# A change to a kernel

A Trainium2 kernel in Tile for eight cores. Each change is traced through the code before it is run; then its result is given, and at the end why.

## The inputs

From the reference program:

~~~python
D_MODEL = 2048
BATCH = 1
SEQ = 1024
DEPTH = 1
MEM_LEN = 256
EPS = 1e-6
Q_BLOCK = 128
NEG_BIG = 1e9
MLA_HEADS = 8
MLA_NOPE = 128
MLA_ROPE = 64
MLA_V = 128
MLA_Q_RANK = 512
MLA_KV_RANK = 512
ROPE_THETA = 10000.0
NSA_HEADS = 4
NSA_DK = 192
NSA_DV = 128
CMP_LEN = 32
CMP_STRIDE = 16
SLC_LEN = 64
SLC_TOPN = 16
WIN = 512
MEM_HEADS = 4
MEM_DH = 128
MLA_WIDTH = MLA_HEADS * MLA_V
NSA_WIDTH = NSA_HEADS * NSA_DV
MEM_WIDTH = MEM_HEADS * MEM_DH
MIX_WIDTH = MLA_WIDTH + NSA_WIDTH + MEM_WIDTH
IN_SPLITS = (
    MLA_Q_RANK, MLA_KV_RANK, MLA_ROPE, MLA_WIDTH,
    NSA_HEADS * NSA_DK, NSA_DK, NSA_DV, NSA_DK, NSA_DV,
    NSA_DK, NSA_DV, 3 * NSA_HEADS, NSA_WIDTH,
    MEM_WIDTH, MEM_WIDTH,
)
D_IN = sum(IN_SPLITS)
kernel_name = "hybrid_mla_nsa_memory_block"
_drawn_inputs = setup_float32
def setup_float32(seed: int = 0) -> dict:
    key = jax.random.key(0)
    ks = jax.random.split(key, 20)
    def nrm(k, shape, scale):
        return jax.random.normal(k, shape, jnp.float32) * scale
    def gain(k, shape):
        return 1.0 + 0.01 * jax.random.normal(k, shape, jnp.float32)
    return {
        "x": nrm(ks[0], (BATCH, SEQ, D_MODEL), 1.0),
        "mem": nrm(ks[1], (BATCH, MEM_LEN, D_MODEL), 1.0),
        "norm_g": gain(ks[2], (DEPTH, D_MODEL)),
        "w_in": nrm(ks[3], (DEPTH, D_MODEL, D_IN), D_MODEL ** -0.5),
        "q_norm_g": gain(ks[4], (DEPTH, MLA_Q_RANK)),
        "w_uq": nrm(ks[5], (DEPTH, MLA_Q_RANK, MLA_HEADS * (MLA_NOPE + MLA_ROPE)), MLA_Q_RANK ** -0.5),
        "kv_norm_g": gain(ks[6], (DEPTH, MLA_KV_RANK)),
        "w_ukv": nrm(ks[7], (DEPTH, MLA_KV_RANK, MLA_HEADS * (MLA_NOPE + MLA_V)), MLA_KV_RANK ** -0.5),
        "cmp_pe_k": nrm(ks[8], (DEPTH, CMP_LEN, NSA_DK), 0.02),
        "cmp_pe_v": nrm(ks[9], (DEPTH, CMP_LEN, NSA_DV), 0.02),
        "cmp_w1k": nrm(ks[10], (DEPTH, CMP_LEN * NSA_DK, NSA_DK), (CMP_LEN * NSA_DK) ** -0.5),
        "cmp_w2k": nrm(ks[11], (DEPTH, NSA_DK, NSA_DK), NSA_DK ** -0.5),
        "cmp_w1v": nrm(ks[12], (DEPTH, CMP_LEN * NSA_DV, NSA_DV), (CMP_LEN * NSA_DV) ** -0.5),
        "cmp_w2v": nrm(ks[13], (DEPTH, NSA_DV, NSA_DV), NSA_DV ** -0.5),
        "mem_norm_g": gain(ks[14], (DEPTH, D_MODEL)),
        "w_mem_kv": nrm(ks[15], (DEPTH, D_MODEL, 2 * MEM_WIDTH), D_MODEL ** -0.5),
        "w_out": nrm(ks[16], (DEPTH, MIX_WIDTH, D_MODEL), MIX_WIDTH ** -0.5),
        "final_norm_g": gain(ks[17], (D_MODEL,)),
    }
def setup_float32(seed=0):
    import zlib
    import numpy as np
    out = dict(_drawn_inputs(seed))
    spreads = {}
    factors = {'norm_g': 8.0,
     'q_norm_g': 8.0,
     'kv_norm_g': 8.0,
     'cmp_pe_k': 8.0,
     'cmp_pe_v': 64.0,
     'cmp_w1k': 4.211,
     'cmp_w2k': 4.26,
     'mem_norm_g': 8.0,
     'final_norm_g': 31.896}
    for name, (base, spread) in spreads.items():
        noise = np.random.default_rng([zlib.crc32(name.encode()), seed]).standard_normal(out[name].shape)
        drawn = base * np.exp(spread * noise) if base else spread * noise
        out[name] = __import__('jax').numpy.asarray(drawn.astype(out[name].dtype))
    for name, factor in factors.items():
        out[name] = (out[name] * factor).astype(out[name].dtype)
    return out
def setup_inputs():
    return {k: jnp.asarray(v).astype(jnp.bfloat16) for k, v in setup_float32(0).items()}
~~~

## The kernel

This version passes the check below. Parts that the changes do not touch are left out, as marked.

~~~python
import numpy as np
import ml_dtypes
from contextlib import ExitStack
import concourse.bass as bass
import concourse.tile as tile
from concourse import mybir
from concourse.libnrt import PhysicalAddress, get_dma_mask_from_physical, logical_to_physical_core_id
from concourse.kernels.custom_comms.mesh import (
    tile_mesh_allgather_device,
    tile_mesh_alltoall_device,
)
F32 = mybir.dt.float32
F16 = mybir.dt.float16
BF16 = mybir.dt.bfloat16
ACT = mybir.ActivationFunctionType
ALU = mybir.AluOpType
AX = mybir.AxisListType
NEG = -1e30
GROUPS = [list(range(8))]
ALL = ("core_a", "core_b", "hbm")
OFF_LORA, OFF_KR, OFF_ZMLA, OFF_QN, OFF_KV = 0, 1024, 1088, 2112, 2880
OFF_G, OFF_ZN, OFF_QM, OFF_ZM = 3840, 3852, 4364, 4876
def input_shard_spec():
    return {
        "x": (None, ("core_a", "core_b"), None),
        "mem": (None, ALL, None),
        "w_mem_kv": (None, None, ALL),
        "cmp_w1k": (None, ALL, None),
        "cmp_w1v": (None, ALL, None),
        "cmp_pe_k": (None, ALL, None),
        "cmp_pe_v": (None, ALL, None),
        "w_uq": (None, None, ALL),
        "w_ukv": (None, None, ALL),
    }
def _tables():
    i = np.arange(128)[:, None]
    msk = np.zeros((2, 128, 1024), np.float32)
    vld = np.zeros((2, 128, 4), np.float32)
    for par in range(2):
# ... lines 40 to 44 left out
        for j in range(4):
            t = 2 * j * 128 + tt
            n = np.arange(128)[None]
            msk[par, :, 512 + 128 * j : 640 + 128 * j] = np.where((16 * n + 31 <= t) & (n < 63), 0, NEG)
            vld[par, :, j] = (t[:, 0] >= 31).astype(np.float32)
    dmask = np.where(np.arange(128)[None] <= i, 0, NEG)
    sl = 2.0 ** (-8.0 * np.arange(1, 5) / 4)
    ali = np.zeros((4, 1152), np.float32)
    for h in range(4):
        ali[h, :1024] = sl[h] * np.arange(1024)
        ali[h, 1024:1087] = sl[h] * (np.arange(63) * 16 + 15.5)
    pos = np.arange(1024, dtype=np.float32)
    inv = 10000.0 ** (-np.arange(0, 64, 2, dtype=np.float32) / 64)
# ... lines 58 to 61 left out
    return dict(
        msk=msk.astype(bf), vld=vld, dmask=dmask.astype(bf), ali=ali.astype(np.float16),
        cs=cs.astype(np.float16), id16=np.eye(128, dtype=np.float16), idbf=np.eye(128).astype(bf),
    )
ARRIVAL = (1, 2, 4, 5, 6, 3, 7)
def gather_to_rank0(tc, every, mine, stream, groups):
    sem_of = {r: i for i, g in enumerate(groups) for r in g}
    with tc.collective(replica_groups=GROUPS, shared_outs=[every[:]], sems=len(groups), stream=stream) as cc:
        for arm in tc.SwitchCoreId([mybir.EngineType.Pool], n=256):
            node, base = arm.node_id_4, arm.logical - arm.logical % 8
            phys = [logical_to_physical_core_id(base + r, node, trn_type="TRN2") for r in range(8)]
            me = arm.pa.phys
            if arm.logical == base:
                cc.wait_entry_barrier(synchronizes=[every[:]])
                for i, g in enumerate(groups):
                    inc = sum(bin(get_dma_mask_from_physical(phys[r], me)).count("1") for r in g)
                    cc.wait_inc(cc.sems[i], inc, acquire=[every[:, r - 1, :] for r in g])
            else:
                r = arm.logical - base
                pa = PhysicalAddress.from_phys(phys[0], node_id=node)
                cc.remote_dma(
                    every[:, r - 1, :], mine, remote_sem=cc.sems[sem_of[r]], pid=pa.pnc,
                    routing_id=pa.rid, dma_engine_mask=get_dma_mask_from_physical(me, phys[0]),
                )
def kernel(tc, ins, outs):
    ET = mybir.EngineType
    with tc.manual_schedule(engines={ET.PE, ET.DVE, ET.Activation, ET.SP}):
        _body(tc, ins, outs)
def _body(tc, ins, outs):
    nc = tc.nc
    out = outs[0]
    PE, DVE, SC, PL, SP = nc.tensor, nc.vector, nc.scalar, nc.gpsimd, nc.sync
    T = {k: nc.inline_tensor(v, name=f"tab_{k}") for k, v in _tables().items()}
    pid = nc.partition_id()
    par = pid % 2
    hd = pid // 2
    wv = ins["w_in"][0].rearrange("(p k) c -> p k c", k=16)
    NS = 192.0 ** -0.5
    es = ExitStack()
    with es:
        cst = es.enter_context(tc.tile_pool(name="cst", bufs=1))
        wk = es.enter_context(tc.tile_pool(name="wk", bufs=2))
        psA = es.enter_context(tc.tile_pool(name="psA", bufs=2, space=bass.MemoryType.PSUM))
        psT = es.enter_context(tc.tile_pool(name="psT", bufs=2, space=bass.MemoryType.PSUM))
        psC = es.enter_context(tc.tile_pool(name="psC", bufs=2, space=bass.MemoryType.PSUM))
        def A():
            return psA.tile([128, 1024], F32, name="A", tag="A")
        def TF():
            return psT.tile([128, 512], F32, name="T", tag="T")
        def CT():
            flip[0] ^= 1
            return TF() if flip[0] else C()
        flip = [0]
        def TT():
            return TF()[:].bitcast(F16)
        def C():
            return psC.tile([128, 512], F32, name="C", tag="C")
        mhalf = cst.tile([128, 16], F32, name="mhalf")
        PL.memset(mhalf[:], -0.5)
        st1c = tc.tile_pool(name="st1", bufs=1, side="right")
        s1 = st1c.__enter__()
        atc = tc.tile_pool(name="at", bufs=1)
        at = atc.__enter__()
        e0c = tc.tile_pool(name="e0", bufs=1)
        e0 = e0c.__enter__()
        xs = e0.tile([128, 2048], BF16, name="xs")
        for h in range(2):
            SP.dma_start(xs[:, h * 1024 : h * 1024 + 1024], ins["x"][0, bass.ds(par * 128, 128), h * 1024 : h * 1024 + 1024])
        id16 = cst.tile([128, 128], F16, name="id16")
        SC.dma_start(id16[:], T["id16"][:])
        gx = cst.tile([128, 16], BF16, name="gx")
        SC.dma_start(gx[:], ins["norm_g"][0].rearrange("(p k) -> p k", k=16))
        gm = cst.tile([128, 16], BF16, name="gm")
        SC.dma_start(gm[:], ins["mem_norm_g"][0].rearrange("(p k) -> p k", k=16))
        xT = s1.tile([128, 4, 8, 16, 32], F16, name="xT")
        memT = s1.tile([128, 8, 16, 32], F16, name="memT")
        xts = e0.tile([128, 4, 16, 32], F16, name="xts")
        mts = s1.tile([128, 16, 32], F16, name="mts")
        mt0 = e0.tile([128, 16, 32], F16, name="mt0")
        ms = e0.tile([32, 2048], BF16, name="ms")
        wA = e0.tile([128, 16, 128], BF16, name="wA")
        wB = e0.tile([128, 16, 128], BF16, name="wB")
        wC = s1.tile([128, 16, 128], BF16, name="wC")
        wD = s1.tile([128, 16, 256], BF16, name="wD")
        wE = s1.tile([128, 16, 128], BF16, name="wE")
        wF = s1.tile([128, 16, 128], BF16, name="wF")
        wG = s1.tile([128, 16, 128], BF16, name="wG")
        wmk = s1.tile([128, 16, 128], BF16, name="wmk")
        is67 = (pid + 2) // 8
        is7 = (pid + 1) // 8
        oa = hd * 320 + par * 192 - is67 * 512 - is7 * 512 + OFF_KV
        ob = hd * 320 + par * 192 - is67 * 256 - is7 * (512 + 2304) + (OFF_KV + 64)
        oa = nc.s_assert_within(oa, 0, 5324)
        ob = nc.s_assert_within(ob, 0, 5324)
        SP.dma_start(ms[:], ins["mem"][0])
        SP.dma_start(wB[:, :, 0:64], wv[:, :, bass.ds(oa, 64)])
        SP.dma_start(wB[:, :, 64:128], wv[:, :, bass.ds(ob, 64)])
        def after(i, on):
            tc.add_manual_dep(
                i.ins, on.ins.name,
                mybir.DependencyInfo(mybir.DependencyClass.Sync, mybir.DependencyReason.DATA),
                reason="keeps the transfer this starts behind the exchange queued before it",
            )
        def load(dst, src, on):
            after(SP.dma_start(dst, src), on)
        def rstd_diag(src, p, nm):
            j1 = e0.tile([128, 1024], BF16, name="j1", tag="j1", bufs=1)
            j2 = e0.tile([128, 1024], BF16, name="j2", tag="j2", bufs=1)
            sa = cst.tile([128, 1], F32, name=f"sa{nm}")
            sb = cst.tile([128, 1], F32, name=f"sb{nm}")
            DVE.scalar_tensor_tensor(j2[0:p, :], src[:, 0:1024], 1.0, src[:, 0:1024], ALU.mult, ALU.mult, accum_out=sb[0:p, :])
            SC.activation(j1[0:p, :], src[:, 1024:2048], ACT.Square, accum_out=sa[0:p, :])
            DVE.tensor_scalar(sa[0:p, :], sa[0:p, :], sb[0:p, :], 2048e-6, ALU.add, ALU.add)
            r = cst.tile([128, 1], F32, name=f"r{nm}")
            PL.tensor_tensor(r[0:p, :], sa[0:p, :], mhalf[0:p, 0:1], ALU.pow)
            dg = cst.tile([128, 128], F16, name=f"dg{nm}")
            DVE.tensor_scalar(dg[0:p, 0:p], id16[0:p, 0:p], r[0:p, :], 2048.0 ** 0.5, ALU.mult, ALU.mult)
            return dg
        gxf = cst.tile([128, 16], F32, name="gxf")
        gmf = cst.tile([128, 16], F32, name="gmf")
# ... lines 182 to 187 left out
        def ev_dve(q, k0, k1):
            DVE.tensor_tensor(
                xts[:, :, 4 * q + k0 : 4 * q + k1, :],
                px[q][:, k0 * 128 : k1 * 128].rearrange("p (k c i) -> p c k i", c=4, i=32),
                gxf[:, 4 * q + k0 : 4 * q + k1].unsqueeze(1).unsqueeze(3).to_broadcast([128, 4, k1 - k0, 32]),
                ALU.mult,
            )
        def ev_act(q, k):
            SC.activation(xts[:, :, 4 * q + k, :], px[q][:, k * 128 : k * 128 + 128].rearrange("p (c i) -> p c i", c=4), ACT.Copy, scale=gxf[:, 4 * q + k : 4 * q + k + 1])
# ... lines 197 to 200 left out
        ev_dve(3, 0, 4)
        with tc.collective(replica_groups=GROUPS, shared_outs=[xT[:]], sems=4, stream="x") as cc:
            incs = [
                cc.remote_dma_broadcast_einops(
                    xT[:, c].rearrange("p r k i -> p r (k i)"), xts[:, c].rearrange("p k i -> p (k i)"),
                    remote_sem=cc.sems[c], repeat="R p f -> S p R f",
                )
                for c in range(4)
            ]
            for c in range(4):
                cc.wait_inc(cc.sems[c], incs[c], acquire=[xT[:, c]])
        dgm = rstd_diag(ms[:], 32, "m")
        DVE.tensor_copy(gmf[:], gm[:])
        msv = ms[:].rearrange("p (d k) -> p d k", k=16)
        cmm = C()
        for k in range(16):
            i = PE.matmul(cmm[:, k * 32 : k * 32 + 32], msv[:, :, k], dgm[0:32, 0:32], start=True, stop=True)
            if k == 0:
                load(wA[:], wv[:, :, bass.ds(pid * 128 + OFF_LORA, 128)], i)
        DVE.tensor_copy(mt0[:].rearrange("p k i -> p (k i)"), cmm[:])
        warm = TF()
        for k in range(18):
            PE.matmul(warm[:, 0:256], wB[:, 0, :], xs[:, 0:256], start=True, stop=True)
        w1kA = at.tile([128, 4, 192], BF16, name="w1kA")
        w1kB = at.tile([128, 2, 192], BF16, name="w1kB")
        w1v = at.tile([128, 4, 128], BF16, name="w1v")
        w1k = ins["cmp_w1k"][0].rearrange("(l d) c -> d l c", d=192)
        peA = at.tile([128, 4], BF16, name="peA")
        peB = at.tile([128, 2], BF16, name="peB")
        peV = at.tile([128, 4], BF16, name="peV")
        pk = ins["cmp_pe_k"][0].rearrange("l d -> d l")
        w2k0 = at.tile([128, 192], BF16, name="w2k0")
        w2k1 = at.tile([128, 192], BF16, name="w2k1")
        w2v = at.tile([128, 128], BF16, name="w2v")
        PL.memset(w2k1[0:64, :], 0.0)
        msk = at.tile([128, 1024], BF16, name="msk")
        vld = at.tile([128, 4], F32, name="vld")
        dmask = at.tile([128, 128], BF16, name="dmask")
        idbf = at.tile([128, 128], BF16, name="idbf")
        cs = at.tile([128, 1024], F16, name="cs")
        ali = T["ali"]
        ksB = at.tile([65, 1024], F16, name="ksB")
        kwB = at.tile([65, 1024], F16, name="kwB")
        kcmB = at.tile([65, 128], F16, name="kcmB")
        wuq_r = at.tile([128, 4, 192], BF16, name="wuq_r")
        wukv_r = at.tile([128, 4, 256], BF16, name="wukv_r")
        gqk = at.tile([128, 8], BF16, name="gqk")
        q1n = at.tile([128, 512], F16, name="q1n")
        q2n = at.tile([65, 512], F16, name="q2n")
        g4 = at.tile([128, 512], F16, name="g4")
        qm = at.tile([128, 512], F16, name="qm")
        SC.dma_start(idbf[:], T["idbf"][:])
        SC.dma_start(dmask[:], T["dmask"][:])
        SC.dma_start(vld[:], T["vld"][:].rearrange("a p c -> p a c")[:, bass.ds(par, 1), :].rearrange("p a c -> p (a c)"))
        SC.dma_start(peA[:], pk[0:128])
        SC.dma_start(peB[0:64], pk[128:192, 0:2])
        SC.dma_start(peB[64:128], pk[128:192, 2:4])
        SC.dma_start(peV[:], ins["cmp_pe_v"][0].rearrange("l d -> d l"))
        SC.dma_start(ksB[64:65, :], ali[bass.ds(hd, 1), 0:1024])
        SC.dma_start(kwB[64:65, :], ali[bass.ds(hd, 1), 0:1024])
        SC.dma_start(kcmB[64:65, :], ali[bass.ds(hd, 1), 1024:1152])
        def loads_a(on):
            load(gqk[:, 0:4], ins["q_norm_g"][0].rearrange("(k p) -> p k", p=128), on)
            load(gqk[:, 4:8], ins["kv_norm_g"][0].rearrange("(k p) -> p k", p=128), on)
            load(wuq_r[:], ins["w_uq"][0].rearrange("(k p) c -> p k c", p=128), on)
            load(wukv_r[:], ins["w_ukv"][0].rearrange("(k p) c -> p k c", p=128), on)
            load(msk[:], T["msk"][:].rearrange("a p c -> p a c")[:, bass.ds(par, 1), :].rearrange("p a c -> p (a c)"), on)
            load(cs[:], T["cs"][:], on)
        def loads_b(on):
            load(wF[:], wv[:, :, bass.ds(hd * 128 + OFF_QM, 128)], on)
            load(wmk[:], ins["w_mem_kv"][0].rearrange("(p k) c -> p k c", k=16), on)
            load(wE[:], wv[:, :, bass.ds(hd * 128 + OFF_ZN, 128)], on)
            load(wG[:], wv[:, :, bass.ds(hd * 128 + OFF_ZM, 128)], on)
            load(w1kA[:], w1k[0:128], on)
            load(w1kB[0:64], w1k[128:192, 0:2, :], on)
            load(w1kB[64:128], w1k[128:192, 2:4, :], on)
            load(w1v[:], ins["cmp_w1v"][0].rearrange("(l d) c -> d l c", d=128), on)
            load(w2k0[:], ins["cmp_w2k"][0, 0:128, :], on)
            load(w2k1[64:128, :], ins["cmp_w2k"][0, 128:192, :], on)
            load(w2v[:], ins["cmp_w2v"][0], on)
        PL.memset(wD[:, :, 192:256], 0.0)
        PL.memset(q2n[64:65, :], 1.0)
        gqkf = at.tile([128, 8], F32, name="gqkf")
        wuq = at.tile([128, 4, 256], F16, name="wuq")
        wukv = at.tile([128, 4, 256], F16, name="wukv")
        def f_wmla():
            DVE.tensor_copy(gqkf[:], gqk[:])
            for k in range(4):
                g = gqkf[:, k : k + 1]
                DVE.tensor_scalar(wuq[:, k, 0:192], wuq_r[:, k, :], g, NS, ALU.mult, ALU.mult)
                DVE.tensor_scalar(wuq[:, k, 192:224], wuq_r[:, k, 160:192], g, NS, ALU.mult, ALU.mult)
                DVE.tensor_scalar(wuq[:, k, 224:256], wuq_r[:, k, 128:160], g, NS, ALU.mult, ALU.mult)
                SC.activation(wukv[:, k, :], wukv_r[:, k, :], ACT.Copy, scale=gqkf[:, 4 + k : 5 + k])
        k2 = at.tile([65, 1024], F16, name="k2")
        PL.memset(k2[64:65, :], 0.0)
        krt = at.tile([128, 1024], F16, name="krt")
        def f_kr():
            DVE.tensor_copy(krt[0:64, :], kv_all[64:128, 7, :])
            DVE.tensor_copy(krt[64:96, :], kv_all[96:128, 7, :])
            DVE.tensor_copy(krt[96:128, :], kv_all[64:96, 7, :])
            t1 = wk.tile([128, 1024], F16, name="pt", tag="pt", bufs=3)[0:64, :]
            t2 = wk.tile([128, 1024], F16, name="pt", tag="pt", bufs=3)[0:64, :]
            DVE.tensor_tensor(t1, krt[0:64, :], cs[0:64, :], ALU.mult)
            DVE.tensor_tensor(t2, krt[64:128, :], cs[64:128, :], ALU.mult)
            DVE.tensor_tensor(k2[0:64, :], t1, t2, ALU.add)
        lora = e0.tile([128, 1024], F16, name="lora")
        ssq_s = cst.tile([128, 8], F32, name="ssq_s")
        kvs = e0.tile([128, 1024], F16, name="kvs")
        sq = e0.tile([128, 1024], BF16, name="sq", tag="sq", bufs=1)
        ones = cst.tile([128, 1], BF16, name="ones")
        PL.memset(ones[:], 1.0)
        def nat(t, c):
            return t[:, 0:1024].rearrange("p (r c i) -> p r c i", c=2, i=64)[:, :, c, :]
# ... lines 314 to 326 left out
        def nat(t, c):
            return t[:, 0:1024].rearrange("p (r c q i) -> p c r q i", c=2, q=2, i=32)[:, c]
        def psv(c):
            return c[:].rearrange("p (q r i) -> p r q i", q=2, i=32)
# ... lines 331 to 337 left out
        kv_all = cst.tile([128, 8, 1024], F16, name="kv_all")
# ... lines 339 to 347 left out
        kcB = at.tile([128, 1040], F16, name="kcB")
# ... lines 349 to 353 left out
        def add_pe(src, pe, n, nm):
            t = at.tile([128, n, 64], F16, name=f"cp{nm}")
            DVE.tensor_tensor(
                t[:, :, 0:63],
                src.rearrange("p (n l) -> p l n", l=16)[:, 0:n, :],
                pe.unsqueeze(2).to_broadcast([128, n, 63]),
                ALU.add,
            )
            return t
# ... lines 363 to 368 left out
        lora_all = cst.tile([128, 8, 1024], F16, name="lora_all")
        ssq_all = cst.tile([128, 8, 8], F32, name="ssq_all")
        with tc.collective(replica_groups=GROUPS, shared_outs=[lora_all[:], ssq_all[:]], sems=2, stream="lo") as cc:
            i0 = cc.remote_dma_broadcast_einops(lora_all[:], lora[:], remote_sem=cc.sems[0], repeat="R p f -> S p R f")
            i1 = cc.remote_dma_broadcast_einops(ssq_all[:], ssq_s[:], remote_sem=cc.sems[1], repeat="R p f -> S p R f")
            cc.wait_inc(cc.sems[0], i0, acquire=[lora_all[:]])
            cc.wait_inc(cc.sems[1], i1, acquire=[ssq_all[:]])
        c, t5 = proj(wD[:, :, 128:256], par)
        loads_a(t5)
# ... lines 378 to 383 left out
        at2c = tc.tile_pool(name="at2", bufs=1, reuse_waits="tile")
        at2 = at2c.__enter__()
        kmv_all = at2.tile([128, 8, 256], F16, name="kmv_all")
        vm = at.tile([128, 2, 128], F16, name="vm")
        def v_nat(src, nm):
            t = TT()
            for b in range(8):
                PE.transpose(t[:, b * 128 : (b + 1) * 128], src[:, b * 128 : (b + 1) * 128], id16[:])
            v = at2.tile([128, 8, 128], F16, name=nm)
            DVE.tensor_copy(v[:].rearrange("p a b -> p (a b)"), t[:])
            return v
        km = kmv_all[:, bass.ds(hd, 1), :].rearrange("p a f -> p (a f)")
        def mem_v():
            t = TT()
            for b in range(2):
                PE.transpose(t[:, b * 128 : (b + 1) * 128], kmv_all[:, bass.ds(hd + 4, 1), b * 128 : (b + 1) * 128].rearrange("p a f -> p (a f)"), id16[:])
            SC.copy(vm[:].rearrange("p a b -> p (a b)"), t[:, 0:256])
        gate = at.tile([128, 4, 3], F32, name="gate")
        def gates():
            gt = TT()
            for j in range(4):
                PE.transpose(gt[:, j * 128 : (j + 1) * 128], g4[:, j * 128 : (j + 1) * 128], id16[:])
            gview = gt[:, 0:512].rearrange("p (j c) -> p j c", c=128)[:, :, 64:67]
            SC.activation(gate[:], gview, ACT.Tanh, scale=0.5)
            DVE.tensor_scalar(gate[:], gate[:], 0.5, 0.5, ALU.mult, ALU.add)
            DVE.tensor_tensor(gate[:, :, 0:1], gate[:, :, 0:1], vld[:].unsqueeze(2), ALU.mult)
        vs = v_nat(kv_all[:, 3, :], "vs")
        vw = v_nat(kv_all[:, 5, :], "vw")
        def mem_proj():
            c, _ = proj(wF, par)
            SC.activation(qm[:], c[:], ACT.Copy, scale=128.0 ** -0.5)
            c = C()
            for k in range(16):
                PE.matmul(c[:, 0:256], wmk[:, k, :], memT[:, :, k, :], start=(k == 0), stop=(k == 15))
            kmv = cst.tile([128, 256], F16, name="kmv")
            SC.copy(kmv[:], c[:, 0:256])
            tile_mesh_allgather_device(tc, kmv_all[:], kmv[:], "R p f -> S p R f", replica_groups=GROUPS, stream="me")
        hp = at.tile([128, 192], F16, name="hp")
        hp_all = at.tile([128, 8, 192], F16, name="hp_all")
        PL.memset(hp[:], 0.0)
        cp = {}
        def compression_in():
            cp["A"] = add_pe(kvf[:, bass.ds(pid * 4, 1008)], peA[:], 4, "A")
            cp["B"] = add_pe(kcB[:, bass.ds(pid * 4, 1008)], peB[:], 2, "B")
            cp["V"] = add_pe(kvf[:, bass.ds(pid * 4 + 1024, 1008)], peV[:], 4, "V")
# ... lines 429 to 444 left out
        kcmA = at.tile([128, 128], F16, name="kcmA")
        vcm = at.tile([128, 128], F16, name="vcm")
        hs = at.tile([128, 3, 64], F32, name="hs")
        hk = at.tile([128, 3, 128], F16, name="hk")
        PL.memset(hk[:], 0.0)
        def finish_s():
            t = wk.tile([128, 512], F32, name="th", tag="th")[:, 0:384].rearrange("p (a f) -> p a f", a=2)
            PL.tensor_tensor(t, hp_all[:, 0:2, :], hp_all[:, 2:4, :], ALU.add)
            for r in (4, 6):
                PL.tensor_tensor(t, t, hp_all[:, r : r + 2, :], ALU.add)
            PL.tensor_tensor(hs[:].rearrange("p m n -> p (m n)"), t[:, 0], t[:, 1], ALU.add)
        def finish_a():
            th = at.tile([128, 3, 64], F32, name="hth")
            SC.activation(th[:], hs[:], ACT.Tanh, scale=0.5)
            DVE.scalar_tensor_tensor(hk[:, :, 0:63], th[:, :, 0:63], 1.0, hs[:, :, 0:63], ALU.add, ALU.mult)
        def finish_b():
            c = C()
            PE.matmul(c[:, 0:128], w2k0[:, 0:128], hk[:, 0, :], start=True, stop=False)
            PE.matmul(c[:, 0:128], w2k1[:, 0:128], hk[:, 1, :], start=False, stop=True)
            PE.matmul(c[:, 128:256], w2k0[:, 64:192], hk[:, 0, :], start=True, stop=False)
            PE.matmul(c[:, 128:256], w2k1[:, 64:192], hk[:, 1, :], start=False, stop=True)
            PE.matmul(c[:, 256:384], hk[:, 2, :], w2v[:], start=True, stop=True)
            DVE.tensor_scalar(kcmA[:], c[:, 0:128], 0.5, None, ALU.mult)
            DVE.tensor_scalar(kcmB[0:64, :], c[64:128, 128:256], 0.5, None, ALU.mult)
            DVE.tensor_scalar(vcm[:], c[:, 256:384], 0.5, None, ALU.mult)
        z_mla = cst.tile([128, 1024], F16, name="z_mla")
        u_n = at2.tile([128, 512], F16, name="u_n")
        u_m = at2.tile([128, 512], F16, name="u_m")
        def f_z(w, dst, sel):
            def go():
                ps, _ = proj(w, sel)
                th = wk.tile([128, 512], F32, name="th", tag="th")
                SC.activation(th[:], ps[:], ACT.Tanh, scale=0.5)
                if isinstance(sel, int):
                    for q in range(2):
                        DVE.scalar_tensor_tensor(
                            dst[:].rearrange("p (r c i) -> p c r i", c=4, i=32)[:, 2 * sel + q],
                            th[:, q * 256 : q * 256 + 256].rearrange("p (r i) -> p r i", i=32), 1.0,
                            ps[:, q * 256 : q * 256 + 256].rearrange("p (r i) -> p r i", i=32),
                            ALU.add, ALU.mult,
                        )
                else:
                    DVE.scalar_tensor_tensor(dst[:], th[:], 1.0, ps[:], ALU.add, ALU.mult)
            return go
        q1 = at2.tile([128, 1024], F16, name="q1")
        q2 = at2.tile([65, 1024], F16, name="q2")
        k1 = at2.tile([128, 1024], F16, name="k1")
        v = at2.tile([128, 8, 128], F16, name="v")
        PL.memset(q2[64:65, :], 0.0)
        fr = at.tile([128, 16], F32, name="fr")
        Fb = at2.tile([128, 1024], F16, name="Fb")
        fr16 = at.tile([128, 16], F16, name="fr16")
        fs = at.tile([128, 16], F32, name="fs")
        def f_stats():
            for i in range(2):
                DVE.reduce_sum(fs[:, 8 * i : 8 * i + 8], ssq_all[:, 4 * i : 4 * i + 4, :].rearrange("p r b -> p b r"), axis=AX.X)
            DVE.tensor_scalar(fs[:], fs[:], 1.0 / 512, 1e-6, ALU.mult, ALU.add)
            PL.tensor_tensor(fr[:], fs[:], mhalf[:], ALU.pow)
        def f_F():
            DVE.tensor_copy(fr16[:], fr[:])
            for hf in range(2):
                a = CT()
                for b in range(4):
                    PE.matmul(a[:, b * 128 : (b + 1) * 128], fr16[:, 8 + 4 * hf + b : 9 + 4 * hf + b].to_broadcast([128, 128]), id16[:], start=True, stop=True)
                SC.copy(Fb[:, hf * 512 : hf * 512 + 512], a[:])
        def lin(w, k0, c0, sl):
            c = CT()
            for k in range(4):
                PE.matmul(c[:], w[:, k, c0 : c0 + 128], lora_all[:, k0 + k, sl], start=(k == 0), stop=(k == 3))
            return c
        def f_q1(hf):
            sl = slice(hf * 512, hf * 512 + 512)
            c = lin(wuq, 0, 0, sl)
            SC.copy(q1[:, sl], c[:])
        def f_q2(hf):
            sl = slice(hf * 512, hf * 512 + 512)
            c = lin(wuq, 0, 128, sl)
            t = wk.tile([128, 512], F16, name="q2a", tag="q2a", bufs=1)
            t2 = wk.tile([64, 512], F16, name="q2b", tag="q2b", bufs=1)
            SC.copy(t[:], c[:])
            DVE.tensor_tensor(t2[:], t[64:128, :], cs[64:128, sl], ALU.mult)
            DVE.tensor_tensor(t[0:64, :], t[0:64, :], cs[0:64, sl], ALU.mult)
            DVE.tensor_tensor(q2[0:64, sl], t[0:64, :], t2[:], ALU.add)
        def f_k1(hf):
            sl = slice(hf * 512, hf * 512 + 512)
            c = lin(wukv, 4, 0, sl)
            DVE.tensor_tensor(k1[:, sl], c[:], Fb[:, sl], ALU.mult)
        def f_v(hf):
            c = CT()
            for b in range(4):
                for k in range(4):
                    PE.matmul(c[:, b * 128 : (b + 1) * 128], lora_all[:, 4 + k, hf * 512 + b * 128 : hf * 512 + (b + 1) * 128], wukv[:, k, 128:256], start=(k == 0), stop=(k == 3))
            for b in range(4):
                SC.activation(v[:, hf * 4 + b, :], c[:, b * 128 : (b + 1) * 128], ACT.Copy, scale=fr[:, 8 + hf * 4 + b : 9 + hf * 4 + b])
        o1 = at2.tile([128, 2, 8, 64], F16, name="o1")
        o1d = at2.tile([128, 4, 8, 64], F16, name="o1d")
        o2 = [cst.tile([128, 8, 128], F16, name="o20"), at2.tile([128, 8, 128], F16, name="o21")]
        def spread(t):
            src = o1[:, t].rearrange("p (c q) i -> p q c i", q=2)
            dst = o1d[:, 2 * t : 2 * t + 2].rearrange("p q (c e) i -> p e q c i", e=2)
            for e in range(2):
                DVE.tensor_copy(dst[:, e], src)
        bal = {"d": 0.0, "a": 0.0}
        class Part:
            def __init__(s, pairs, n, masks, gate, vals, tgt, col=0, qs=None):
                s.pairs, s.n, s.masks, s.gate, s.vals, s.tgt, s.col, s.qs = pairs, n, masks, gate, vals, tgt, col, qs
        class Target:
            def __init__(s, nparts, write, cols=1):
                s.left = [nparts] * cols
                s.seen = [False] * cols
                s.write, s.ps = write, None
        class Unit:
            def __init__(s, parts):
                s.parts = parts
            def S(s):
                a = A()
                s.P = wk.tile([128, 1024], F16, name="P", tag="P", bufs=3)
                off = 0
                for p in s.parts:
                    p.off = off
                    off += p.n
                    c0 = p.off
                    while c0 < p.off + p.n:
                        c1 = min(p.off + p.n, (c0 // 512 + 1) * 512)
                        r0, r1 = c0 - p.off, c1 - p.off
                        ms = [(max(m, r0), min(m + mk.shape[1], r1), m, mk) for m, mk in p.masks if m < r1 and m + mk.shape[1] > r0]
                        for i, (lh, rh) in enumerate(p.pairs):
                            PE.matmul(a[:, c0:c1], lh, rh[:, r0:r1], start=(i == 0), stop=(i == len(p.pairs) - 1 and not ms))
                        for i, (b0, b1, m, mk) in enumerate(ms):
                            PE.matmul(a[:, p.off + b0 : p.off + b1], idbf[:], mk[:, b0 - m : b1 - m], start=False, stop=(i == len(ms) - 1))
                        c0 = c1
                s.a = a
            def M(s):
                a = s.a
                np_ = len(s.parts)
                s.sm = wk.tile([128, 4], F32, name="sm", tag="sm", bufs=4)
                m = wk.tile([128, 4], F32, name="m", tag="m", bufs=4)
# ... lines 582 to 595 left out
            def D(s):
                np_ = len(s.parts)
                rc = wk.tile([128, 4], F32, name="rc", tag="rc", bufs=4)
                DVE.tensor_scalar(rc[:, 0:np_], s.sm[:, 0:np_], 1e-20, None, ALU.add)
                DVE.reciprocal(rc[:, 0:np_], rc[:, 0:np_])
                for k, p in enumerate(s.parts):
                    p.dg = wk.tile([128, 128], F16, name="dg", tag="dg", bufs=8)
# ... lines 603 to 608 left out
            def X(s):
                s.pt = wk.tile([128, 1024], F16, name="pt", tag="pt", bufs=3)
# ... lines 611 to 640 left out
        o1a = at2.tile([128, 512], F16, name="o1a")
        def w_sw(j, first):
            def go(ps):
                sl = slice(j * 128, (j + 1) * 128)
                if first:
                    DVE.tensor_copy(o1a[:, sl], ps[:, 0:128])
                else:
                    DVE.tensor_tensor(o1a[:, sl], ps[:, 0:128], o1a[:, sl], ALU.add)
            return go
        def w_cmp(ps):
            t = wk.tile([128, 512], F16, name="oc", tag="oc", bufs=1)
            DVE.tensor_tensor(t[:], ps[:], o1a[:], ALU.add)
            DVE.scalar_tensor_tensor(o1[:, 0].rearrange("p s i -> p (s i)"), t[:], 0.5, u_n[:], ALU.mult, ALU.mult)
            spread(0)
        def w_mem(ps):
            DVE.scalar_tensor_tensor(o1[:, 1].rearrange("p s i -> p (s i)"), ps[:], 0.5, u_m[:], ALU.mult, ALU.mult)
            spread(1)
        def w_o2(b):
            def go(ps):
                DVE.scalar_tensor_tensor(
                    o2[b % 2][:, b - b % 2 : b - b % 2 + 2, :], ps[:, 0:128].unsqueeze(1).to_broadcast([128, 2, 128]), 0.5,
                    z_mla[:, b * 128 : (b + 1) * 128].unsqueeze(1).to_broadcast([128, 2, 128]), ALU.mult, ALU.mult,
                )
            return go
# ... lines 665 to 681 left out
        def mla(b):
            n = (b + 1) * 128
            return Unit([Part([(q1[:, b * 128 : n], k1[:]), (q2[:, b * 128 : n], k2[:])], n, [(n - 128, dmask[:])], None, [v[:, i, :] for i in range(8)], Target(1, w_o2(b)), qs=fr[:, b : b + 1])])
# ... lines 685 to 693 left out
        fill = {i: [] for i in range(len(units) + 3)}
        fill[0] = [lambda: f_q1(0), lambda: f_q2(0)]
        fill[1] = [mem_proj]
        fill[2] = [f_z(wE, u_n, par), compression_in]
        fill[3] = [f_z(wG, u_m, par), partial_compression]
        fill[4] = [mem_v, f_F, lambda: f_q1(1), lambda: f_k1(0), lambda: f_q2(1), finish_s]
        fill[5] = [lambda: f_k1(1), lambda: f_v(0), lambda: f_v(1), finish_a]
        fill[6] = [finish_b]
        CLOSE = 3
        N = len(units)
        r1 = cst.tile([128, 4, 8, 64], F16, name="r1")
        r1v = r1[:].rearrange("p t (h a) i -> p t h (a i)", a=2)
        r2 = {1: cst.tile([128, 8, 128], F16, name="r21")}
        ob = {}
        def open_out():
            wop = es.enter_context(tc.tile_pool(name="wop", bufs=1, side="right"))
            w = ob["w"] = wop.tile([128, 16, 1024], BF16, name="w_out")
            ob["y"] = wop.tile([128, 2, 1024], F32, name="y")
            ob["xr"] = wop.tile([128, 2, 1024], BF16, name="xr")
            ob["gf"] = wop.tile([128, 1024], BF16, name="gf")
            ob["every"] = [wop.tile([128, 7, 1024], BF16, name="every1")]
            ob["yg"] = {1: wop.tile([128, 1024], F32, name="yg1")}
            ob["yo"] = {1: wop.tile([128, 1024], BF16, name="yo1")}
            wov = ins["w_out"][0].rearrange("(k p) c -> p k c", p=128)
            for c4 in list(range(8, 16)) + list(range(8)):
                SP.dma_start(w[:, c4, :], wov[:, c4, bass.ds(par * 1024, 1024)])
                if c4 == 11:
                    SP.dma_start(ob["xr"][:], ins["x"][0].rearrange("(q p) c -> p q c", q=2)[:, :, bass.ds(par * 1024, 1024)])
            SP.dma_start(ob["gf"][:], ins["final_norm_g"][bass.ds(par * 1024, 1024)].partition_broadcast(128))
        def f_out(q, n):
            def go():
                c = CT()
                sl = slice(n * 512, n * 512 + 512)
                for i in range(8):
                    PE.matmul(c[:], r1v[:, 2 * (i // 4) + q, i % 4], ob["w"][:, 8 + i, sl], start=(i == 0), stop=(i == 7))
                DVE.tensor_tensor(ob["y"][:, q, sl], c[:], ob["xr"][:, q, sl], ALU.add)
            return go
        CHUNKS = [[(0, 512), (512, 256), (768, 256)], [(0, 512), (512, 512)]]
        ssy = [cst.tile([128, len(c)], F32, name=f"ssy{q}") for q, c in enumerate(CHUNKS)]
        ssa = [cst.tile([128, 8, len(c)], F32, name=f"ssa{q}") for q, c in enumerate(CHUNKS)]
        def f_mla(q, n):
            def go():
                c = CT()
                c0, w = CHUNKS[q][n]
                sl = slice(c0, c0 + w)
                for h in range(8):
                    PE.matmul(c[:, 0:w], r2[q][:, h, :], ob["w"][:, h, sl], start=(h == 0), stop=(h == 7))
                yy = ob["y"][:, q, sl]
                DVE.tensor_tensor(yy, c[:, 0:w], yy, ALU.add)
                jk = wk.tile([128, 512], BF16, name="jk", tag="jk", bufs=1)
                SC.activation(jk[:, 0:w], yy, ACT.Square, accum_out=ssy[q][:, n : n + 1])
                DVE.tensor_tensor((ob["yg"] if q else ob["yo"])[q][:, sl], yy, ob["gf"][:, sl], ALU.mult)
                if n == len(CHUNKS[q]) - 1:
                    tile_mesh_allgather_device(tc, ssa[q][:], ssy[q][:], "R p f -> S p R f", replica_groups=GROUPS, stream=f"s{q}")
            return go
        def finalize(q, every):
            st = cst.tile([128, 1], F32, name=f"st{q}")
            ry = cst.tile([128, 1], F32, name=f"ry{q}")
            yo = ob["yo"][q]
            DVE.reduce_sum(st[:], ssa[q][:, bass.ds(hd * 2, 2), :].rearrange("p a b -> p (a b)"), axis=AX.X)
            DVE.tensor_scalar(st[:], st[:], 1.0 / 2048, 1e-6, ALU.mult, ALU.add)
            PL.tensor_tensor(ry[:], st[:], mhalf[:, 0:1], ALU.pow)
            DVE.tensor_scalar(yo[:, 0:640], ob["yg"][q][:, 0:640], ry[:], None, ALU.mult)
            SC.activation(yo[:, 640:1024], ob["yg"][q][:, 640:1024], ACT.Copy, scale=ry[:])
            gather_to_rank0(tc, every, yo[:], f"f{q}", [(1, 2), (4, 5, 6), (3, 7)])
        def finalize_at_rank0(every, own):
            gather_to_rank0(tc, every, ob["yo"][0][:], "f0", [(1,), (2, 4), (5, 6), (3, 7)])
            st = cst.tile([128, 4], F32, name="st0")
            ry = cst.tile([128, 4], F32, name="ry0")
            DVE.reduce_sum(st[:], ssa[0][:].rearrange("p (c e) b -> p c (e b)", e=2), axis=AX.X)
            DVE.tensor_scalar(st[:], st[:], 1.0 / 2048, 1e-6, ALU.mult, ALU.add)
            PL.tensor_tensor(ry[:], st[:], mhalf[:, 0:4], ALU.pow)
            DVE.tensor_scalar(own[:], ob["yo"][0][:], ry[:, 0:1], None, ALU.mult)
            for R in ARRIVAL:
                c = R // 2
                DVE.tensor_scalar(every[:, R - 1, :], every[:, R - 1, :], ry[:, c : c + 1], None, ALU.mult)
        fill[13] = [f_out(1, 0)]
        fill[14] = [f_out(1, 1)]
        fill[15] = [f_out(0, 0)]
        fill[16] = [f_mla(1, 0)]
        fill[17] = [f_mla(1, 1)]
        fill[18] = [lambda: finalize(1, ob["every"][0]), f_out(0, 1)]
        for i in range(N + 3):
# ... lines 777 to 782 left out
            if 0 <= i - 1 < N:
                units[i - 1].D()
            if 0 <= i - 3 < N and i > N:
                units[i - 3].V()
            for f in fill.get(i, []):
                f()
            if i == CLOSE:
                st1c.__exit__(None, None, None)
                open_out()
            if 0 <= i - 3 < N and i <= N:
                units[i - 3].V()
            if i - 3 == n_nsa - 1:
                tile_mesh_alltoall_device(tc, r1[:], o1d[:], "R p t S i -> S p t R i", replica_groups=GROUPS, stream="a1")
            if i - 3 == n_nsa + 2:
                tile_mesh_alltoall_device(tc, r2[1][:], o2[1][:], replica_groups=GROUPS, stream="a2")
        o2last = o2[0]
        at2c.__exit__(None, None, None)
        atc.__exit__(None, None, None)
        fin = es.enter_context(tc.tile_pool(name="fin", bufs=1, reuse_waits="tile"))
        r2[0] = fin.tile([128, 8, 128], F16, name="r20")
        tile_mesh_alltoall_device(tc, r2[0][:], o2last[:], replica_groups=GROUPS, stream="a3")
        ob["yo"][0] = fin.tile([128, 1024], BF16, name="yo0")
        own = fin.tile([128, 1024], BF16, name="own")
        every0 = lora_all[:].bitcast(BF16)
        for n in range(3):
            f_mla(0, n)()
        finalize_at_rank0(every0, own)
        for core in tc.Switch({mybir.EngineType.SP: pid}, n=8):
            if core:
                continue
            for q, every, mine in ((1, ob["every"][0], ob["yo"][1]), (0, every0, own)):
                SP.dma_start(out[0, q * 128 : q * 128 + 128, 0:1024], mine[:])
                for R in ARRIVAL:
                    b, c0 = 2 * (R // 2) + q, (R % 2) * 1024
                    SP.dma_start(out[0, b * 128 : b * 128 + 128, c0 : c0 + 1024], every[:, R - 1, :])
~~~

## The check

Each version is built for the chip and then run in the instruction-level simulator with its race detector on. The run must end, and the outputs must be finite and agree with the reference within bounds. A version can fail by a data race, a semaphore race, a deadlock, NaN or inf, wrong values, a read of memory that it has not written, or a refusal by the build. The simulator fills memory that was never written with NaN and refuses most reads of bytes that still belong to an earlier tile. Tile gives a tile its slot at its first write; tiles of one tag take their slots in the order in which the code first writes them, while other ready work may be reordered; a deadlock over slots is found when the kernel is built.

## Change 1, to the kernel above

~~~diff
--- before.py
+++ after.py
@@ -64,23 +64,25 @@
         cs=cs.astype(np.float16), id16=np.eye(128, dtype=np.float16), idbf=np.eye(128).astype(bf),
     )
 ARRIVAL = (1, 2, 4, 5, 6, 3, 7)
-def gather_to_rank0(tc, every, mine, stream, groups):
-    sem_of = {r: i for i, g in enumerate(groups) for r in g}
-    with tc.collective(replica_groups=GROUPS, shared_outs=[every[:]], sems=len(groups), stream=stream) as cc:
-        for arm in tc.SwitchCoreId([mybir.EngineType.Pool], n=256):
-            node, base = arm.node_id_4, arm.logical - arm.logical % 8
-            phys = [logical_to_physical_core_id(base + r, node, trn_type="TRN2") for r in range(8)]
-            me = arm.pa.phys
-            if arm.logical == base:
-                cc.wait_entry_barrier(synchronizes=[every[:]])
-                for i, g in enumerate(groups):
+def gather_to_rank0(tc, cc, parts, first):
+    for arm in tc.SwitchCoreId([mybir.EngineType.Pool], n=256):
+        node, base = arm.node_id_4, arm.logical - arm.logical % 8
+        phys = [logical_to_physical_core_id(base + r, node, trn_type="TRN2") for r in range(8)]
+        me = arm.pa.phys
+        if arm.logical == base:
+            if first is not None:
+                cc.wait_entry_barrier(synchronizes=first)
+            for buf, _, groups in parts:
+                for sem, g in groups:
                     inc = sum(bin(get_dma_mask_from_physical(phys[r], me)).count("1") for r in g)
-                    cc.wait_inc(cc.sems[i], inc, acquire=[every[:, r - 1, :] for r in g])
-            else:
-                r = arm.logical - base
-                pa = PhysicalAddress.from_phys(phys[0], node_id=node)
+                    cc.wait_inc(sem, inc, acquire=[buf[:, r - 1, :] for r in g])
+        else:
+            r = arm.logical - base
+            pa = PhysicalAddress.from_phys(phys[0], node_id=node)
+            for buf, mine, groups in parts:
+                (sem,) = [sm for sm, g in groups if r in g]
                 cc.remote_dma(
-                    every[:, r - 1, :], mine, remote_sem=cc.sems[sem_of[r]], pid=pa.pnc,
+                    buf[:, r - 1, :], mine, remote_sem=sem, pid=pa.pnc,
                     routing_id=pa.rid, dma_engine_mask=get_dma_mask_from_physical(me, phys[0]),
                 )
 def kernel(tc, ins, outs):
@@ -156,6 +158,7 @@
         SP.dma_start(ms[:], ins["mem"][0])
         SP.dma_start(wB[:, :, 0:64], wv[:, :, bass.ds(oa, 64)])
         SP.dma_start(wB[:, :, 64:128], wv[:, :, bass.ds(ob, 64)])
+        SP.dma_start(wA[:, 0:8], wv[:, 0:8, bass.ds(pid * 128 + OFF_LORA, 128)])
         def after(i, on):
             tc.add_manual_dep(
                 i.ins, on.ins.name,
@@ -214,9 +217,10 @@
         msv = ms[:].rearrange("p (d k) -> p d k", k=16)
         cmm = C()
         for k in range(16):
-            i = PE.matmul(cmm[:, k * 32 : k * 32 + 32], msv[:, :, k], dgm[0:32, 0:32], start=True, stop=True)
+            mm = PE.matmul(cmm[:, k * 32 : k * 32 + 32], msv[:, :, k], dgm[0:32, 0:32], start=True, stop=True)
             if k == 0:
-                load(wA[:], wv[:, :, bass.ds(pid * 128 + OFF_LORA, 128)], i)
+                load(wA[:, 8:16], wv[:, 8:16, bass.ds(pid * 128 + OFF_LORA, 128)], mm)
+                m0 = mm
         DVE.tensor_copy(mt0[:].rearrange("p k i -> p (k i)"), cmm[:])
         warm = TF()
         for k in range(18):
@@ -249,16 +253,16 @@
         q2n = at.tile([65, 512], F16, name="q2n")
         g4 = at.tile([128, 512], F16, name="g4")
         qm = at.tile([128, 512], F16, name="qm")
-        SC.dma_start(idbf[:], T["idbf"][:])
-        SC.dma_start(dmask[:], T["dmask"][:])
-        SC.dma_start(vld[:], T["vld"][:].rearrange("a p c -> p a c")[:, bass.ds(par, 1), :].rearrange("p a c -> p (a c)"))
-        SC.dma_start(peA[:], pk[0:128])
-        SC.dma_start(peB[0:64], pk[128:192, 0:2])
-        SC.dma_start(peB[64:128], pk[128:192, 2:4])
-        SC.dma_start(peV[:], ins["cmp_pe_v"][0].rearrange("l d -> d l"))
-        SC.dma_start(ksB[64:65, :], ali[bass.ds(hd, 1), 0:1024])
-        SC.dma_start(kwB[64:65, :], ali[bass.ds(hd, 1), 0:1024])
-        SC.dma_start(kcmB[64:65, :], ali[bass.ds(hd, 1), 1024:1152])
+        load(idbf[:], T["idbf"][:], m0)
+        load(dmask[:], T["dmask"][:], m0)
+        load(vld[:], T["vld"][:].rearrange("a p c -> p a c")[:, bass.ds(par, 1), :].rearrange("p a c -> p (a c)"), m0)
+        load(peA[:], pk[0:128], m0)
+        load(peB[0:64], pk[128:192, 0:2], m0)
+        load(peB[64:128], pk[128:192, 2:4], m0)
+        load(peV[:], ins["cmp_pe_v"][0].rearrange("l d -> d l"), m0)
+        load(ksB[64:65, :], ali[bass.ds(hd, 1), 0:1024], m0)
+        load(kwB[64:65, :], ali[bass.ds(hd, 1), 0:1024], m0)
+        load(kcmB[64:65, :], ali[bass.ds(hd, 1), 1024:1152], m0)
         def loads_a(on):
             load(gqk[:, 0:4], ins["q_norm_g"][0].rearrange("(k p) -> p k", p=128), on)
             load(gqk[:, 4:8], ins["kv_norm_g"][0].rearrange("(k p) -> p k", p=128), on)
@@ -731,6 +735,7 @@
         CHUNKS = [[(0, 512), (512, 256), (768, 256)], [(0, 512), (512, 512)]]
         ssy = [cst.tile([128, len(c)], F32, name=f"ssy{q}") for q, c in enumerate(CHUNKS)]
         ssa = [cst.tile([128, 8, len(c)], F32, name=f"ssa{q}") for q, c in enumerate(CHUNKS)]
+        PL.memset(ssa[0][:], 1.0)
         def f_mla(q, n):
             def go():
                 c = CT()
@@ -743,10 +748,10 @@
                 jk = wk.tile([128, 512], BF16, name="jk", tag="jk", bufs=1)
                 SC.activation(jk[:, 0:w], yy, ACT.Square, accum_out=ssy[q][:, n : n + 1])
                 DVE.tensor_tensor((ob["yg"] if q else ob["yo"])[q][:, sl], yy, ob["gf"][:, sl], ALU.mult)
-                if n == len(CHUNKS[q]) - 1:
+                if q and n == len(CHUNKS[q]) - 1:
                     tile_mesh_allgather_device(tc, ssa[q][:], ssy[q][:], "R p f -> S p R f", replica_groups=GROUPS, stream=f"s{q}")
             return go
-        def finalize(q, every):
+        def finalize(q):
             st = cst.tile([128, 1], F32, name=f"st{q}")
             ry = cst.tile([128, 1], F32, name=f"ry{q}")
             yo = ob["yo"][q]
@@ -755,11 +760,10 @@
             PL.tensor_tensor(ry[:], st[:], mhalf[:, 0:1], ALU.pow)
             DVE.tensor_scalar(yo[:, 0:640], ob["yg"][q][:, 0:640], ry[:], None, ALU.mult)
             SC.activation(yo[:, 640:1024], ob["yg"][q][:, 640:1024], ACT.Copy, scale=ry[:])
-            gather_to_rank0(tc, every, yo[:], f"f{q}", [(1, 2), (4, 5, 6), (3, 7)])
-        def finalize_at_rank0(every, own):
-            gather_to_rank0(tc, every, ob["yo"][0][:], "f0", [(1,), (2, 4), (5, 6), (3, 7)])
+        def scale_at_rank0(every, own):
             st = cst.tile([128, 4], F32, name="st0")
             ry = cst.tile([128, 4], F32, name="ry0")
+            DVE.tensor_copy(ssa[0][:, 0, :], ssy[0][:])
             DVE.reduce_sum(st[:], ssa[0][:].rearrange("p (c e) b -> p c (e b)", e=2), axis=AX.X)
             DVE.tensor_scalar(st[:], st[:], 1.0 / 2048, 1e-6, ALU.mult, ALU.add)
             PL.tensor_tensor(ry[:], st[:], mhalf[:, 0:4], ALU.pow)
@@ -772,7 +776,7 @@
         fill[15] = [f_out(0, 0)]
         fill[16] = [f_mla(1, 0)]
         fill[17] = [f_mla(1, 1)]
-        fill[18] = [lambda: finalize(1, ob["every"][0]), f_out(0, 1)]
+        fill[18] = []
         for i in range(N + 3):
             if i < N:
                 units[i].S()
@@ -804,9 +808,19 @@
         ob["yo"][0] = fin.tile([128, 1024], BF16, name="yo0")
         own = fin.tile([128, 1024], BF16, name="own")
         every0 = lora_all[:].bitcast(BF16)
-        for n in range(3):
-            f_mla(0, n)()
-        finalize_at_rank0(every0, own)
+        every1 = ob["every"][0]
+        finalize(1)
+        with tc.collective(replica_groups=GROUPS, shared_outs=[every1[:], every0, ssa[0][:]], sems=7, stream="f") as cc:
+            sm = cc.sems
+            gather_to_rank0(tc, cc, [(every1[:], ob["yo"][1][:], [(sm[0], (1, 2, 4)), (sm[1], (5, 6, 3, 7))])], [every1[:], every0, ssa[0][:]])
+            f_out(0, 1)()
+            for n in range(3):
+                f_mla(0, n)()
+            gather_to_rank0(tc, cc, [
+                (ssa[0][:, 1:8, :], ssy[0][:], [(sm[2], (1, 2, 3, 4, 5, 6, 7))]),
+                (every0, ob["yo"][0][:], [(sm[3], (1,)), (sm[4], (2, 4)), (sm[5], (5, 6)), (sm[6], (3, 7))]),
+            ], None)
+        scale_at_rank0(every0, own)
         for core in tc.Switch({mybir.EngineType.SP: pid}, n=8):
             if core:
                 continue
~~~

### Trace

1. The hunks, in order.
   - `gather_to_rank0` now takes an open collective, a list of `(buf, mine, groups)` and `first`.
   - The first half of `wA` loads early on SP; the second half keeps its dependency on the k=0 matmul, renamed `mm`, which is kept as `m0`.
   - Ten small loads (`idbf` to `kcmB`) move from the SC queue to SP behind `m0`.
   - `PL.memset(ssa[0][:], 1.0)` is new, and the `s0` allgather is gone (`if q and`).
   - `finalize` loses its gather. `finalize_at_rank0` becomes `scale_at_rank0`, with a copy of `ssy[0]` into `ssa[0][:, 0, :]`.
   - `fill[18]` is emptied.
   - One collective `f` with 7 semaphores wraps gather, `f_out(0, 1)`, three `f_mla(0, n)` and a second gather.

2. `wA`. The early DMA writes `wA[:, 0:8]` from `wv[:, 0:8, ...]`, and `load(wA[:, 8:16], wv[:, 8:16, ...], mm)` writes the rest. Slices k = 0..7 and 8..15 cover all 16 with no overlap, and the columns `pid * 128 + OFF_LORA` agree. The readers are in the partly left-out `proj` calls, after both writes in the text, and Tile orders them behind both DMAs. The name `i` has no other printed use that this rename breaks.

3. The ten loads. Could SP now block on something that itself needs a later SP load? `m0` needs `ms` and `dgm`. `ms` is loaded at the top of SP, `dgm` needs `id16` on SC plus `mhalf`, and none of the ten feeds it. The other work before `m0` on PE uses `xs`, also loaded earlier. SP therefore stalls until `m0` and then proceeds. The DMAs are plain, uncast ones, which the Trainium skill's page on DMA allows from SP as well as ACT. `par` and `hd` are already used in SP addresses. `idbf`, `vld`, `ksB` and the rest are created in `at` and first read in `gates`, the units and the compression, later in the code. `PL.memset` touches none of these rows.

4. Initialisation of `ssa[0]`. Who writes its 8×3 values before `DVE.reduce_sum(st[:], ssa[0]...)`? On rank 0, index 0 comes from `DVE.tensor_copy(ssa[0][:, 0, :], ssy[0][:])`, and indices 1 to 7 from peers through `ssa[0][:, 1:8, :]`, where `buf[:, r - 1, :]` is index r: r=1 gives 1, r=4 gives 4, r=7 gives 7. On the other ranks indices 1 to 7 hold the memset 1.0. A pair of foreign slots sums to 6, so `ry` is about (6/2048)^-0.5, near 18, finite. No NaN is read. Scaled leftovers in `every0` on those ranks are not sent to `out`, since the SP Switch skips nonzero cores.

5. Memset against remote write. The memset is a Pool write to `ssa[0]`, and `ssa[0][:]` is named in `shared_outs`, so the collective's readiness follows it. Rank 0's `wait_entry_barrier(synchronizes=first)` names all three buffers. Rank 0's later copy touches bytes 0..11 per partition while peers write 12..95, and it is traced after the collective. Nothing collides there.

6. Semaphore counts. Part one: `sm[0]` for (1, 2, 4), `sm[1]` for (5, 6, 3, 7). Part two: `sm[2]` for all seven ranks; `sm[3]` (1), `sm[4]` (2, 4), `sm[5]` (5, 6), `sm[6]` (3, 7). Every r from 1 to 7 is in exactly one group per part, so the one-element unpacking succeeds. For r=4 the sender adds to `sm[0]`, `sm[2]` and `sm[4]`, each popcount(mask) once. Rank 0 waits for the full sum of each group, never a partial one, so no other set of increments can satisfy a wait early. Indices 0..6 fit `sems=7`.

7. Second gather with `first` = None. Can a late sender write before rank 0 is ready? Readiness is declared once for all three buffers at entry. `every0` is `lora_all`; its printed readers `f_q1`, `f_q2`, `f_k1` and `f_v` end in fill 5, far earlier in the text. Nothing on rank 0 between the two gathers touches `every0` or `ssa[0]`: `f_out` and `f_mla` use `ob["y"]`, `r1`, `r2[0]`, `ssy[0]`, `ob["yo"][0]`. How `remote_dma` waits for the entry inside a second Switch is builder behaviour not printed; stream `x` already puts four remote transfers in one collective.

8. Deadlock through Pool. Rank 0's Pool sits in waits for `sm[0]` and `sm[1]`, which need peers' `yo[1]`. A peer's `finalize(1)` needs `ssa[1]`, whose allgather was traced in fill 17, and `PL` pow for `ry`, traced before the gather. The body between the gathers uses PE, DVE and SC only, and the nested allgather is removed for q=0. `r2[0]` comes from `a3`, traced before `f`. Were Pool to run the first Switch ahead of `a3`, peers would only send and go on, so rank 0 would be released. No cycle appears.

9. Moved compute. `f_out(0, 1)` writes `y[:, 0, 512:1024]` before `f_mla(0, 1)` (512..767) and `f_mla(0, 2)` (768..1023) read it; columns 0..511 came from fill 15. `ob["yo"][0]` is created before `f_mla(0, 0)` writes it. `finalize(1)` uses `cst` and `wop`, which remain open after `atc` and `at2c` exit. `CT()` still allocates one bank per call, each freed by a DVE read in the same function, in order.

10. Values and completion. `mine` for part two is `ssy[0]` (three accumulators, all written by the three `f_mla`) and `yo[0]`; Tile makes the sends wait for them. On rank 0, `wait_inc(sm[2], ..., acquire=...)` covers `ssa[0]` and `sm[3..6]` cover every `every0[:, R - 1, :]` scaled by `ry[:, R // 2]`. Summing e=0,1 joins the two column halves of one row block, as before, and own uses c=0. The outputs of `every1` are read by SP after the acquire on `sm[0]` and `sm[1]`. The DMA page of the Trainium skill says only the full completion count means data landed; these waits demand it.

11. Weighing. No printed line gives a fault. The riskiest new access is the peers' late write of `ssa[0][:, 1:8, :]` and `every0` under one early barrier. It is closed by `shared_outs=[every1[:], every0, ssa[0][:]]` with the matching `synchronizes` list, and by no later local access until the acquires. The residual doubt is compute and two Switches inside one collective. The forecast is that the version passes.

Verdict before the run: it passes the check (chance of passing: 77 in 100).

### Result

The version passed the check.

## Why change 1 passed

A near version read memory that it had not written, or went out of bounds:

~~~text
concourse.bass_interp.WorkerFailure: Worker process crashed during simulation: 2 (exit code 1), 3 (exit code 1), 4 (exit code 1), 5 (exit code 1), 6 (exit code 1), 7 (exit code 1), 8 (exit code 1)
Worker 2 raised RuntimeError: Attempt to read data for sbuf tensor ssa0_771 (id: 112) accessed memory that's uninitialized
(The other workers' errors are in this exception's `raised`, and on stderr.)
~~~

From that version to this one:

~~~diff
--- before.py
+++ after.py
@@ -736,4 +736,5 @@
         ssy = [cst.tile([128, len(c)], F32, name=f"ssy{q}") for q, c in enumerate(CHUNKS)]
         ssa = [cst.tile([128, 8, len(c)], F32, name=f"ssa{q}") for q, c in enumerate(CHUNKS)]
+        PL.memset(ssa[0][:], 1.0)
         def f_mla(q, n):
             def go():
@@ -763,10 +764,6 @@
             st = cst.tile([128, 4], F32, name="st0")
             ry = cst.tile([128, 4], F32, name="ry0")
-            DVE.tensor_copy(ssa[0][:, 7, :], ssy[0][:])
-            DVE.tensor_tensor(st[:, 0:1], ssa[0][:, 0, 0:1], ssa[0][:, 0, 1:2], ALU.add)
-            DVE.reduce_sum(st[:, 1:4], ssa[0][:, 1:7, :].rearrange("p (c e) b -> p c (e b)", e=2), axis=AX.X)
-            t = cst.tile([128, 4], F32, name="st0b")
-            DVE.reduce_sum(t[:, 0:1], ssa[0][:, 7, :], axis=AX.X)
-            DVE.scalar_tensor_tensor(st[:, 0:1], st[:, 0:1], ssa[0][:, 0, 2:3], t[:, 0:1], ALU.add, ALU.add)
+            DVE.tensor_copy(ssa[0][:, 0, :], ssy[0][:])
+            DVE.reduce_sum(st[:], ssa[0][:].rearrange("p (c e) b -> p c (e b)", e=2), axis=AX.X)
             DVE.tensor_scalar(st[:], st[:], 1.0 / 2048, 1e-6, ALU.mult, ALU.add)
             PL.tensor_tensor(ry[:], st[:], mhalf[:, 0:4], ALU.pow)
@@ -821,5 +818,5 @@
                 f_mla(0, n)()
             gather_to_rank0(tc, cc, [
-                (ssa[0][:], ssy[0][:], [(sm[2], (1, 2, 3, 4, 5, 6, 7))]),
+                (ssa[0][:, 1:8, :], ssy[0][:], [(sm[2], (1, 2, 3, 4, 5, 6, 7))]),
                 (every0, ob["yo"][0][:], [(sm[3], (1,)), (sm[4], (2, 4)), (sm[5], (5, 6)), (sm[6], (3, 7))]),
             ], None)
~~~

Every core runs `scale_at_rank0`, but only rank 0 receives the peers' sums. Ranks 1 to 7 only send, so without a local write their slots of `ssa[0]` for other ranks hold nothing. `DVE.reduce_sum(st[:], ssa[0][:]...)` nevertheless reads all 8 × 3 values on every core. `PL.memset(ssa[0][:], 1.0)` writes all of them first, and `DVE.tensor_copy(ssa[0][:, 0, :], ssy[0][:])` then replaces slot 0.

The near version lacks the memset. There, on a sending core, only slot 7 was written, by `DVE.tensor_copy(ssa[0][:, 7, :], ssy[0][:])`. The next line reads `ssa[0][:, 0, 0:1]`, and the next one `ssa[0][:, 1:7, :]`. The message lists workers 2 to 8 as crashed and prints only worker 2's error, an uninitialized read of `ssa0_771`; the other six errors are not shown. Those seven are likely the sending ranks, and the first bad read is likely the `tensor_tensor`; the message names neither. The rule that decides it is the check's: a version can fail by a read of memory that it has not written, as by this DVE read.

On rank 0 the memset could have collided with arriving sums. `ssa[0][:]` stands in both `shared_outs` and the list given to `wait_entry_barrier`, and `acquire=` holds rank 0's reduction until the count arrives.

The values that `scale_at_rank0` scales on the sending cores never reach `out`, because the final Switch skips every nonzero core. The near fault would therefore not change the output on a chip (not run).

The trace in hindsight. Step 4 decided it: it asked who writes the 24 values and found the memset for the sending ranks. Its figures hold: two slots give 6, and (6/2048)^-0.5 is about 18.5.

Step 8 is false in "Rank 0's Pool sits in waits for `sm[0]` and `sm[1]`". By default `cc.wait_inc` executes nothing and holds no engine; later accesses to the acquired buffers wait. Its finding of no cycle stands.

Steps 2 and 3 rested partly on the left-out `proj` and `px` lines. The pass settles, for the simulator, the doubt about compute and two Switches inside one collective.

To carry over. When a reduction runs on every core but its buffer is filled remotely on one core only, check which local line writes the remaining slots on each of the other cores before the read.
